# A change to a kernel

A Trainium2 kernel in raw Bass. Each change is traced through the code before it is run; then its result is given, and at the end why.

## The inputs

From the reference program:

~~~python
D_MODEL = 1024
BATCH = 1
SEQ = 256
DEPTH = 2
N_A_LAYERS = DEPTH // 2
N_B_LAYERS = DEPTH - N_A_LAYERS
N_DENSE = (DEPTH + 1) // 2
N_MOE = DEPTH // 2
HGRN_HEADS = 8
HGRN_HEAD_DIM = D_MODEL // HGRN_HEADS
HGRN_CHUNK = 64
NSA_HEADS = 16
NSA_KV_HEADS = 4
NSA_HPG = NSA_HEADS // NSA_KV_HEADS
NSA_HEAD_DIM = D_MODEL // NSA_HEADS
N_BRANCH = 3
CMP_BLOCK = 32
CMP_STRIDE = 16
CMP_HIDDEN = 256
SLC_BLOCK = 64
SLC_TOP = 16
WINDOW = 512
Q_BLOCK = 128
REL_BUCKETS = 32
REL_MAX_DIST = 2048
FFN_DIM = 2816
N_EXPERTS = 8
TOP_K = 2
EXPERT_DIM = 3584
NORM_EPS = 1e-6
NEG_INF = -1e30
FORCE_BONUS = 1e4
kernel_name = "hybrid_hgrn2_nsa_yoco_moe"
_drawn_inputs = setup_inputs
def setup_inputs(seed: int = 0) -> dict:
    key = jax.random.key(seed)
    ks = jax.random.split(key, 32)
    f32 = jnp.float32
    H, dh, G = NSA_HEADS, NSA_HEAD_DIM, NSA_KV_HEADS
    def nrm(k, shape, fan_in):
        return jax.random.normal(k, shape, f32) * fan_in ** -0.5
    def gain(k, shape):
        return 1.0 + 0.02 * jax.random.normal(k, shape, f32)
    return {
        'x': jax.random.normal(ks[0], (BATCH, SEQ, D_MODEL), f32),
        'norm_mix_g': gain(ks[1], (DEPTH, D_MODEL)),
        'norm_ffn_g': gain(ks[2], (DEPTH, D_MODEL)),
        'a_w_in': nrm(ks[3], (N_A_LAYERS, D_MODEL, 4 * D_MODEL), D_MODEL),
        'a_w_out': nrm(ks[4], (N_A_LAYERS, D_MODEL, D_MODEL), D_MODEL),
        'a_onorm_g': gain(ks[5], (N_A_LAYERS, HGRN_HEAD_DIM)),
        'lb_param': 0.1 * jax.random.normal(ks[6], (DEPTH, D_MODEL), f32),
        'kv_norm_g': gain(ks[7], (D_MODEL,)),
        'w_kv': nrm(ks[8], (D_MODEL, N_BRANCH * 2 * G * dh), D_MODEL),
        'k_norm_g': gain(ks[9], (N_BRANCH, dh)),
        'cmp_pos_k': 0.02 * jax.random.normal(ks[10], (CMP_BLOCK, dh), f32),
        'cmp_w1_k': nrm(ks[11], (CMP_BLOCK * dh, CMP_HIDDEN), CMP_BLOCK * dh),
        'cmp_w2_k': nrm(ks[12], (CMP_HIDDEN, dh), CMP_HIDDEN),
        'cmp_pos_v': 0.02 * jax.random.normal(ks[13], (CMP_BLOCK, dh), f32),
        'cmp_w1_v': nrm(ks[14], (CMP_BLOCK * dh, CMP_HIDDEN), CMP_BLOCK * dh),
        'cmp_w2_v': nrm(ks[15], (CMP_HIDDEN, dh), CMP_HIDDEN),
        'b_w_in': nrm(ks[16], (N_B_LAYERS, D_MODEL, H * dh + N_BRANCH * H), D_MODEL),
        'b_w_out': nrm(ks[17], (N_B_LAYERS, H * dh, D_MODEL), H * dh),
        'b_qnorm_g': gain(ks[18], (N_B_LAYERS, dh)),
        'rel_bias': 0.2 * jax.random.normal(ks[19], (REL_BUCKETS, H), f32),
        'ffn_w_gu': nrm(ks[20], (N_DENSE, D_MODEL, 2 * FFN_DIM), D_MODEL),
        'ffn_w_down': nrm(ks[21], (N_DENSE, FFN_DIM, D_MODEL), FFN_DIM),
        'moe_router': nrm(ks[22], (N_MOE, D_MODEL, N_EXPERTS), D_MODEL),
        'moe_w_gu': nrm(ks[23], (N_MOE, N_EXPERTS, D_MODEL, 2 * EXPERT_DIM), D_MODEL),
        'moe_w_down': nrm(ks[24], (N_MOE, N_EXPERTS, EXPERT_DIM, D_MODEL), EXPERT_DIM),
    }
def setup_inputs(seed=0):
    import zlib
    import numpy as np
    out = dict(_drawn_inputs(seed))
    spreads = {}
    factors = {'kv_norm_g': 5.87,
     'k_norm_g': 4.062,
     'cmp_pos_k': 22.76,
     'cmp_pos_v': 35.645,
     'b_qnorm_g': 3.703}
    for name, (base, spread) in spreads.items():
        noise = np.random.default_rng([zlib.crc32(name.encode()), seed]).standard_normal(out[name].shape)
        drawn = base * np.exp(spread * noise) if base else spread * noise
        out[name] = __import__('jax').numpy.asarray(drawn.astype(out[name].dtype))
    for name, factor in factors.items():
        out[name] = (out[name] * factor).astype(out[name].dtype)
    return out
~~~

## The kernel

This version passes the check below. Parts that the changes do not touch are left out, as marked.

~~~python
import math
from contextlib import ExitStack
import numpy as np
import concourse.bass as bass
from concourse import mybir
F32 = mybir.dt.float32
F32R = mybir.dt.float32r
I32 = mybir.dt.int32
U32 = mybir.dt.uint32
ALU = mybir.AluOpType
ACT = mybir.ActivationFunctionType
AX = mybir.AxisListType
P = 128
D = 1024
KC = D // P
T = 256
TT = T // P
BANKS = 8
RING, SLOT = 6, 2048
PAIRS = 3
HEADS_A = 8
CH = 32
NCH = T // CH
MID = CH // 2 - 1
FFN = 2816
FK = FFN // P
HB, G, HP, DH = 16, 4, 4, 64
ORDER = tuple(reversed(range(TT)))
CMP, STRIDE, HID = 32, 16, 256
NCMP = T // STRIDE - 1
# ... lines 31 to 33 left out
E, ED = 8, 3584
EK = ED // P
TILE = 96
# ... lines 37 to 65 stand in the diff
    d = np.maximum(dist, 0)
    exact = BUCKETS // 2
# ... lines 68 to 88 left out
    at, out = 0, {}
# ... lines 90 to 99 left out
ROW_MIX, ROW_FFN, ROW_KV, ROW_LB = 0, 2 * KC, 4 * KC, 5 * KC
ROW_O, ROW_Q, ROW_K, ROW_POS = 7 * KC, 7 * KC + 1, 7 * KC + 2, 7 * KC + 5
ROWS = ROW_POS + 2 * CMP * DH // P
# ... lines 103 to 106 left out
def job_table():
# ... lines 108 to 123 left out
    for tt in range(TT):
        for a in range(2):
            job(("A", tt, a))
    for tt in range(TT):
        for a in range(2):
            job(("KH", tt, a))
    for tt in range(TT):
# ... lines 131 to 166 left out
    for tt in ORDER:
# ... lines 168 to 182 left out
    for n in range(2):
        job(("gather", n), 6 + n)
    base, turns = list(used), {}
    def inner(name, bank):
# ... lines 187 to 200 stand in the diff
    names = [(n, b) for n in ("f", "i", "g", "q", "mixA") for b in range(4)]
    for j in range(FFN // 256 + 1):
        if j < FFN // 256:
            names += [("ga", j), ("up", j)]
# ... lines 205 to 219 left out
def trunk(nc, ins, out):
    J, JBASE, JTURN, JPER = job_table()
    HALVES, RAW, RAW_BASE, PAIR, PAIR_BASE = stream_table()
    CPOS, CWIDTH = layout(constants())
    ctx = ExitStack()
    with ctx:
        def sb(name, shape, dt=F32):
            return ctx.enter_context(nc.sbuf_tensor(name, shape, dt))
# ... lines 228 to 233 stand in the diff
            pass
        x_hi = sb("x_hi", [P, KC * T], F32R)
        x_lo = sb("x_lo", [P, KC * T], F32R)
        with nc.sbuf_tensor("silu_g", [P, KC, T], F32) as silu_g:
            pass
        hid = sb("hid", [P, 2, 2, 512], F32R)
        hT = sb("hT", [P, KC, T])
        xn = sb("xn", [P, KC, T])
        const = sb("const", [P, CWIDTH])
        cols = sb("cols", [P, ROWS])
        rstd = sb("rstd", [P, T])
# ... lines 245 to 250 stand in the diff
        arena = sb("arena", [P, AR])
        ps = ctx.enter_context(nc.psum_tensor("ps", [P, BANKS, 512], F32))
        scratch = nc.dram_tensor("bias_rows", (P, HB, T + P), F32, kind="Internal")
        rows_set = ctx.enter_context(nc.semaphore("rows_set"))
        item_rows = nc.dram_tensor("item_rows", (E + 2 * T // TILE, TILE, D), F32, kind="Internal")
        def K(name):
            at, n = CPOS[name]
            return const[:, at:at + n]
        def area(at, *shape, parts=P):
            n = int(np.prod(shape))
            assert at + n <= AR, (at, n)
            v = arena[0:parts, at:at + n]
            if len(shape) == 1:
                return v
            letters = "abcd"[:len(shape)]
            return v.rearrange(f"p ({' '.join(letters)}) -> p {' '.join(letters)}",
                               **{x: s for x, s in zip(letters[1:], shape[1:])})
# ... lines 268 to 314 left out
        RS = area(7360, TT * HB, 2)
# ... lines 316 to 331 stand in the diff
        first_row, second_row = area(7472, E), area(7480, E)
# ... lines 333 to 351 left out
        bank_full = [sem(f"bank_full{b}") for b in range(BANKS)]
        bank_free = [sem(f"bank_free{b}") for b in range(BANKS)]
        slot_ready = [sem(f"slot_ready{s}") for s in range(RING)]
# ... lines 355 to 357 left out
        rows_loaded, small_loaded = sem("rows_loaded"), sem("small_loaded")
        onehot_loaded, ones_row = sem("onehot_loaded"), sem("ones_row")
        eps_set = sem("eps_set")
        hi_ready = [sem(f"hi_ready{m}") for m in range(PAIRS)]
        lo_ready = [sem(f"lo_ready{m}") for m in range(PAIRS)]
        half_used, w1_used = sem("half_used"), sem("w1_used")
        x_hi_ready, x_lo_ready, hid_hi, hid_lo = sem("x_hi_ready"), sem("x_lo_ready"), sem("hid_hi"), sem("hid_lo")
# ... lines 365 to 378 left out
        keys_zero = sem("keys_zero")
        xkv_ready, shifted, keys_copied, rc_ready = sem("xkv_ready"), sem("shifted"), sem("keys_copied"), sem("rc_ready")
        gelu_ready, sq_b, rs_b, norm_b, gates_ready = [sem(n) for n in ("gelu_ready", "sq_b", "rs_b", "norm_b", "gates_ready")]
        pc_shift, pc_exp, pc_ready = sem("pc_shift"), sem("pc_exp"), sem("pc_ready")
        row_max, exp_done, weight_ready, p_ready, pv_done = [sem(n) for n in ("row_max", "exp_done", "weight_ready", "p_ready", "pv_done")]
        top_diff, top_exp, top_sig, mask_ready = sem("top_diff"), sem("top_exp"), sem("top_sig"), sem("mask_ready")
        router_scaled, tok_squared, tok_rstd_ready = sem("router_scaled"), sem("tok_squared"), sem("tok_rstd_ready")
# ... lines 386 to 392 stand in the diff
            if k:
# ... lines 394 to 399 left out
        def evacuated(eng, job):
            b, k = J[job]
            eng.wait_ge(bank_free[b], k + 1)
# ... lines 403 to 409 left out
        DN_ALONE = FFN // 256 - 1
# ... lines 411 to 414 left out
        SPLIT = [n for n in HALVES if n in PAIR]
        PAIR_USER = {m: [n for n in SPLIT if PAIR[n][0] == m] for m in range(PAIRS)}
        def make_hi(eng, name):
            src = raw_arrived(eng, name)
# ... lines 419 to 432 left out
        FIRST_FREE = sorted(range(PAIRS), key=lambda m: SPLIT.index(PAIR_USER[m][-1]))
        def users_done(eng, m):
            halves_used(eng, PAIR_USER[m][-1])
        def pair_ready(eng, name):
# ... lines 437 to 472 stand in the diff
            b, k = JTURN[name]
            return b, JBASE[b] + k + i * JPER[b]
        def state_read(eng, c):
            if (c + 1) % (NCH // TT) == 0:
                filled(eng, ("O", c // (NCH // TT), 1))
            else:
                eng.wait_ge(state_used, sum(x % (NCH // TT) != NCH // TT - 1 for x in range(1, c + 1)))
# ... lines 480 to 488 left out
        def _(sp):
# ... lines 490 to 504 left out
            def small_loads():
# ... lines 506 to 512 left out
                for half in range(2):
                    for at, src in ((ROW_Q, ins["b_qnorm_g"]), (ROW_K, ins["k_norm_g"])):
                        n = src.shape[0]
                        sp.dma_start(rows[at:at + n, DH * half:DH * half + DH], src).then_inc(rows_loaded, 16)
                row_load(ROW_POS, ins["cmp_pos_k"].rearrange("(a b) d -> a (b d)", b=2))
                row_load(ROW_POS + CMP // 2, ins["cmp_pos_v"].rearrange("(a b) d -> a (b d)", b=2))
                sp.dma_start(w_router[:, :, :], ins["moe_router"][0].rearrange("(k p) e -> p k e", p=P)).then_inc(small_loaded, 16)
                sp.dma_start(w_gate[:, :, :], ins["b_w_in"][0].rearrange("(k p) n -> p k n", p=P)[:, :, D:D + 3 * HB]).then_inc(small_loaded, 16)
                for s, n in enumerate(("cmp_w2_k", "cmp_w2_v")):
# ... lines 522 to 527 stand in the diff
                    small_loads()
                if n >= RING:
                    old = HALVES[n - RING]
                    slot_read(old)
                kind, c = name
# ... lines 533 to 538 left out
                elif kind in ("ga", "up"):
                    at = (FFN if kind == "up" else 0) + 256 * c
# ... lines 541 to 543 left out
                elif kind in ("kv0", "k", "v"):
                    at = 512 * c + (256 if kind == "v" else 0) if kind != "kv0" else 256 * c
# ... lines 546 to 548 left out
                elif kind == "w1":
                    w1 = ins["cmp_w1_k" if c < 2 else "cmp_w1_v"].rearrange("(a k p) n -> a p k n", a=2, p=P)
                    sp.dma_start(by_cols, w1[c % 2]).then_inc(slot_ready[s], 16)
                else:
                    sp.dma_start(by_cols, columns(w_out_b, 256 * c, 256)).then_inc(slot_ready[s], 16)
            evacuated(sp, ("down", 3))
            for n in range(E + 2 * T // TILE):
# ... lines 556 to 583 stand in the diff
            sp.wait_ge(routed, 1)
            n_items = sp.value_load(route[0:1, ITEMS:ITEMS + 1], min_val=E, max_val=ITEMS - 1)
            with sp.If(n_items > E):
# ... lines 587 to 595 stand in the diff
            sp.wait_ge(stored, 16 * TT)
        @block.gpsimd
        def _(pool):
# ... lines 599 to 624 left out
                pool.tensor_tensor(xn[:, 0:2, :], xn[:, 0:2, :], xn[:, 2:4, :], ALU.add).then_inc(squares_added, 1)
# ... lines 626 to 632 stand in the diff
            pool.wait_ge(router_scaled, 1)
            mix_gain = cols[:, ROW_MIX + KC:ROW_MIX + 2 * KC]
            pool.tensor_tensor(w_gate[:, :, :], w_gate[:, :, :], mix_gain.unsqueeze(2).to_broadcast([P, KC, 3 * HB]), ALU.mult).then_inc(gate_folded, 1)
# ... lines 636 to 644 left out
            for s in range(2):
                evacuated(pool, ("kv0", s))
                for par in range(2):
                    for gp in range(2):
                        dst = X2[DH * par:DH * par + DH, s, :, :].rearrange("p (j r) t -> p r j t", r=2)[:, gp, :, 0:T - par]
                        src = raw0[DH * gp:DH * gp + DH, 2 * s:2 * s + 2, par:T]
                        pool.dma_start(dst, src).then_inc(shifted, 16)
            low, high = slice(0, DH), slice(DH, P)
# ... lines 653 to 726 left out
            pool.tensor_tensor(tw[:, :, 2:3], tw[:, :, 2:3], tw_gap, ALU.subtract).then_inc(row_index, 1)
            pool.memset(spare, 0.0).then_inc(rows_free, 1)
            pool.wait_ge(rows_free, 1)
# ... lines 730 to 745 stand in the diff
                    pool.indirect_dma_start(picked_rows[tt][a], None, everything,
                                            bass.IndirectOffsetOnAxis(row_at[:, tt, a:a + 1], 0)).then_inc(rows_back[2 * tt + a], 16)
            with pool.Fori(0, n_before_last) as i:
                load_rows(i, item_rows.ap()[bass.ds(i + 1, 1)])
# ... lines 750 to 761 left out
        def _(act):
# ... lines 763 to 993 left out
            for half in range(2):
                if half:
                    heads_out(act, 3)
                for b in (2 * half, 2 * half + 1):
                    for n in (half, half + 2):
                        evacuated(act, ("OT", n))
                    x_hi_of((slice(512 * b, 512 * b + 512), OT[:, 2 * b:2 * b + 2, :].rearrange("p c t -> p (c t)")))
            refill_after(make_hi, act, ("mixB", 0))
            def token_squares(n):
                k = filled(act, ("htok", n))
# ... lines 1004 to 1017 stand in the diff
            act.wait_ge(tok_part_ready, 1)
            for tt in range(TT):
                act.activation(tok_rstd[:, tt:tt + 1], tok_ssq[:, 1, tt:tt + 1], ACT.Ln, bias=tok_part[:, tt:tt + 1], scale=1.0 / D).then_inc(act_step, 1)
            steps[0] += TT
            act.wait_ge(act_step, steps[0])
            act.activation(tok_rstd, tok_rstd, ACT.Exp, scale=-0.5).then_inc(tok_rstd_ready, 1)
# ... lines 1024 to 1073 stand in the diff
            def link(ins_):
# ... lines 1075 to 1077 left out
            dve.memset(eps[:, :], EPS).then_inc(eps_set, 1)
# ... lines 1079 to 1190 left out
            def residual(name):
                for b in range(4):
                    k = filled(dve, (name, b))
                    v = hT[:, 2 * b:2 * b + 2, :]
# ... lines 1195 to 1202 stand in the diff
                for b in range(4):
# ... lines 1204 to 1352 left out
            pv_release(dve, len(units) - 3)
# ... lines 1354 to 1365 stand in the diff
            for tt in range(TT):
# ... lines 1367 to 1386 left out
            dve.tensor_tensor(tw[:, :, 0:1], tw[:, :, 0:1], tok_rstd.unsqueeze(2), ALU.mult).then_inc(top_diff, 1)
            link(dve.memset(flag[:, 0:E], 1.0))
            for n in range(1, TURNS):
                link(dve.tensor_scalar(flag[:, E * n:E * n + E], cnt, float(TILE * n), None, ALU.is_gt))
            link(dve.tensor_tensor_scan(incl, K("ones")[:, 0:TURNS * E], flag, 0.0, ALU.mult, ALU.add))
# ... lines 1392 to 1401 stand in the diff
            dve.wait_ge(top_sig, 1)
            dve.tensor_tensor(tw[:, :, 2:3], tw[:, :, 0:1], tw[:, :, 1:2], ALU.mult).then_inc(top_sig, 1)
            for n in range(4):
                evacuated(dve, ("htok", n))
# ... lines 1406 to 1436 stand in the diff
                    dve.wait_ge(rows_back[2 * tt + a], 16)
# ... lines 1438 to 1446 left out
        def _(pe):
            ident, ones, halves = K("ident"), K("ones"), K("halves")
            def mm(o, w, x, start, stop, **kw):
                return pe.matmul(o, w, x, start=start, stop=stop, **kw)
# ... lines 1451 to 1550 left out
            for tt in range(TT):
# ... lines 1552 to 1558 left out
                for c in range(per):
# ... lines 1560 to 1568 left out
                    if gc >= 1:
                        for a in range(2):
                            evacuated(pe, ("U", gc - 1, a))
                        for h in range(HEADS_A):
                            b = banks[h // 4]
                            at = P * (h % 4) + CH * c
# ... lines 1575 to 1580 left out
            for b4 in range(4):
                pe.wait_ge(osq_ready, 4)
# ... lines 1583 to 1589 stand in the diff
                pe.wait_ge(hid_lo, j + 1)
                for k in range(2):
                    first, final = j == 0 and k == 0, j == FFN // 256 - 1 and k == 1
# ... lines 1593 to 1764 left out
            mm(ps[:, b, 2 * E:3 * E], ones, mask[:, 1, :], False, True, skip_group_check=True).then_inc(bank_full[b], 1)
            def gather(n):
                b = 6 + n
# ... lines 1768 to 1779 stand in the diff
            n_items = pe.value_load(route[0:1, ITEMS:ITEMS + 1], min_val=E, max_val=ITEMS - 1)
            with pe.Fori(0, n_items) as i:
                def free(name):
# ... lines 1783 to 1868 stand in the diff
    import concourse.bacc as _bacc
# ... lines 1870 to 1872 left out
    arrays, ins = {}, {}
# ... lines 1874 to 1876 left out
    for name, a in given.items():
        arrays[f"in_{name}"] = a
        ins[name] = nc.dram_tensor(f"in_{name}", a.shape, _mybir.dt.from_np(a.dtype), kind="ExternalInput").ap()
# ... lines 1880 to 1883 left out
~~~

## The check

Each version is built for the chip and then run in the instruction-level simulator with its race detector on. The run must end, and the outputs must be finite and agree with the reference within bounds. A version can fail by a data race, a semaphore race, a deadlock, NaN or inf, wrong values, a read of memory that it has not written, or a refusal by the build. The simulator fills memory that was never written with NaN and refuses most reads of bytes that still belong to an earlier tile.

## Change 1, to the kernel above

~~~diff
--- before.py
+++ after.py
@@ -37,29 +37,23 @@
 TURNS = -(-T // TILE)
 ITEMS = 16
 assert E + 2 * T // TILE < ITEMS and TURNS == 3
-WIDE = 1024
-WIDTHS = [WIDE] * (ED // WIDE) + [ED % WIDE]
-TILES = len(WIDTHS)
-BANKS_OF = [w // 512 for w in WIDTHS]
-GU_CHUNKS = [w * KC // SLOT for w in WIDTHS]
-DN_CHUNKS = [w * D // P // SLOT for w in WIDTHS]
-LAST = TILES - 1
-assert WIDTHS[LAST] == 512
-def tile_chunks(kind, j):
-    return [(kind, j, q) for q in range((DN_CHUNKS if kind == "dn" else GU_CHUNKS)[j])]
-ITEM = tile_chunks("gate", 0) + tile_chunks("up", 0)
-for _j in range(1, LAST):
-    ITEM += tile_chunks("gate", _j) + tile_chunks("dn", _j - 1) + tile_chunks("up", _j)
-ITEM += tile_chunks("gate", LAST) + tile_chunks("up", LAST) + tile_chunks("dn", LAST - 1) + tile_chunks("dn", LAST)
+GROUPS = TILE // 32
+WIDE = 1792
+TILES = ED // WIDE
+QUARTER = WIDE // 4
+ROWS_DN = WIDE // P
+PIECE = D // 4
+PIECES = WIDE // PIECE
+assert WIDE * TILES == ED and PIECE * PIECES == WIDE and ROWS_DN * D == KC * WIDE
+DEEP = 12
+def tile_chunks(kind, j, qs=range(KC)):
+    return [(kind, j, q) for q in qs]
+ITEM = tile_chunks("gate", 0) + tile_chunks("up", 0) + tile_chunks("gate", 1) + tile_chunks("dn", 0, range(KC // 2))
+ITEM += tile_chunks("up", 1) + tile_chunks("dn", 0, range(KC // 2, KC)) + tile_chunks("dn", 1)
 PER_ITEM = len(ITEM)
-HIDDEN = sum(BANKS_OF)
-TURN_AT = {("gate", j + 1, 1): j for j in range(LAST - 1)}
-TURN_AT[("gate", LAST, 1)] = LAST - 1
-TURN_AT[("dn", LAST - 1, 1)] = LAST
-GATHER_AT = {("dn", LAST - 1, 2): 0, ("dn", LAST - 1, 3): 1}
 LAG = 4
 KEPT = 6
-assert PER_ITEM % RING == 0 and PER_ITEM % PAIRS == 0
+assert PER_ITEM % DEEP == 0
 EPS = 1e-6
 HTOK = (4, 5, 0, 1)
 def bucket(dist):
@@ -187,14 +181,11 @@
         turns[name] = (bank, used[bank] - base[bank])
         used[bank] += 1
     for j in range(TILES):
-        for n in range(BANKS_OF[j]):
-            inner(("gate", j, n), n)
-            inner(("up", j, n), 2 + n)
-            inner(("hT", j, n), 6 + n if j < LAST else 7)
+        for a in range(GROUPS):
+            inner(("gate", j, a), a)
+            inner(("up", j, a), GROUPS + a)
     for b in range(2):
-        inner(("y", b), 4 + b)
-    for n in range(2):
-        inner(("gather", n), 6 + n)
+        inner(("y", b), 6 + b)
     per = [used[b] - base[b] for b in range(BANKS)]
     return jobs, base, turns, per
 def stream_table():
@@ -228,6 +219,8 @@
         def sem(name):
             return ctx.enter_context(nc.semaphore(name))
         ring = sb("ring", [P, RING, SLOT])
+        with nc.sbuf_tensor("more", [P, 2 * PAIRS, SLOT], F32) as more:
+            pass
         w_hi = sb("w_hi", [P, PAIRS, SLOT], F32R)
         w_lo = sb("w_lo", [P, PAIRS, SLOT], F32R)
         with nc.sbuf_tensor("between", [P, 2, KC * T], F32) as between:
@@ -245,6 +238,7 @@
         eps = sb("eps", [P, 1])
         w_router = sb("w_router", [P, KC, E])
         w_gate = sb("w_gate", [P, KC, 3 * HB])
+        x_gain = sb("x_gain", [P, KC])
         w2 = sb("w2", [P, 2, 2, 2, DH])
         tb = sb("tb", [BUCKETS + 1, HB])
         AR = 15500
@@ -316,16 +310,14 @@
         RW = area(7424, TT * HB, 2)
         PCT = area(7488, TT, 2, P, parts=ROWS_C)
         acc = area(2048, TT, D)
-        x_rows, item_x = area(0, TT, D), area(8000, D, parts=TILE)
+        x_rows, item_x = area(0, TT, D), area(8000, GROUPS, PIECE)
         squares = area(4096, 4, 512)
         tok_ssq, tok_rstd, tok_part = area(11122, 2, TT), area(11126, TT), area(11128, TT)
-        xg_hi = x_hi[:, 0:KC * TILE].rearrange("p (c t) -> p c t", c=KC)
-        xg_lo = x_lo[:, 0:KC * TILE].rearrange("p (c t) -> p c t", c=KC)
-        HM = area(4096, WIDE, parts=TILE)
-        SU = area(5120, WIDE, parts=TILE)
-        hid_wide = [hid[:, part, :, :].rearrange("p b n -> p (b n)") for part in range(2)]
-        hid_last = [v[:, KC * TILE:KC * TILE + 4 * TILE] for v in (x_hi, x_lo)]
-        yt = area(6144, D, parts=TILE)
+        XT = area(8768, GROUPS, KC, 32)
+        SU = area(4096, GROUPS, QUARTER)
+        HT = [between[:, j, 0:GROUPS * QUARTER].rearrange("p (a b t) -> p a b t", a=GROUPS, t=32) for j in range(TILES)]
+        yt = area(6144, GROUPS, PIECE)
+        x_mark = area(7536, 1)
         sel = area(7168, TT, TILE)
         picked_rows = [[area(11400 + 2048 * a + D * tt, D) for a in range(2)] for tt in range(TT)]
         at_row, row_hit = area(7424, TT, E), area(7440, TT, 2, E)
@@ -386,7 +378,9 @@
         tok_part_ready = sem("tok_part_ready")
         counted, routed = sem("counted"), sem("routed")
         row_index, rows_kept, rows_free, x_scattered, rows_back, combined = sem("row_index"), sem("rows_kept"), sem("rows_free"), sem("x_scattered"), [sem(f"rows_back{n}") for n in range(2 * TT)], sem("combined")
-        sel_ready, xg_hi_ready, x_rows_ready, item_x_in = [sem(n) for n in ("sel_ready", "xg_hi_ready", "x_rows_ready", "item_x_in")]
+        sel_ready, x_ready, x_rows_ready, item_x_in = [sem(n) for n in ("sel_ready", "x_ready", "x_rows_ready", "item_x_in")]
+        more_ready = [sem(f"more_ready{s}") for s in range(DEEP - RING)]
+        chunk_used, hidden_turned, x_turned = sem("chunk_used"), sem("hidden_turned"), sem("x_turned")
         stored = sem("stored")
         def free_bank(eng, job):
             b, k = J[job]
@@ -437,36 +431,26 @@
             m, k = PAIR[name]
             eng.wait_ge(lo_ready[m], k + 1)
             return w_hi[:, m, :], w_lo[:, m, :]
-        def item_arrived(eng, m, i):
-            eng.wait_ge(slot_ready[m % RING], 16 * (RAW_BASE[m % RING] + m // RING + 1) + i * (16 * PER_ITEM // RING))
-        def pair_count(m, i):
-            return PAIR_BASE[m % PAIRS] + m // PAIRS + i * (PER_ITEM // PAIRS)
-        FILLS = {}
-        for m, (kind, j, half) in enumerate(ITEM):
-            if half == GU_CHUNKS[j] - 1 and kind != "dn":
-                FILLS[m] = (kind, j, BANKS_OF[j] - 1)
+        def chunk_slot(m):
+            s = m % DEEP
+            if s < RING:
+                return ring[:, s, 0:WIDE], slot_ready[s], RAW_BASE[s]
+            s -= RING
+            return more[:, FIRST_FREE[s // 2] + PAIRS * (s % 2), 0:WIDE], more_ready[s], 0
+        def chunk_arrived(eng, m, i):
+            v, ready, before = chunk_slot(m)
+            eng.wait_ge(ready, 16 * (before + m // DEEP + 1) + i * (16 * PER_ITEM // DEEP))
+            return v
+        CHUNK_AT = {name: m for m, name in enumerate(ITEM)}
+        FILLS = {m: (kind, j, GROUPS - 1) for m, (kind, j, q) in enumerate(ITEM) if kind != "dn" and q == KC - 1}
         FILLS[PER_ITEM - 1] = ("y", 1)
         ALONE = [m for m in range(PER_ITEM) if m not in FILLS]
-        def item_half_used(eng, m, i):
+        def item_chunk_used(eng, m, i):
             if m in FILLS:
                 b, n = bank_count(FILLS[m], i)
                 eng.wait_ge(bank_full[b], n + 1)
             else:
-                eng.wait_ge(half_used, DN_ALONE + ALONE.index(m) + 1 + i * len(ALONE))
-        def item_hi(eng, m, i):
-            item_arrived(eng, m, i)
-            eng.activation(w_hi[:, m % PAIRS, :], ring[:, m % RING, :], ACT.Copy).then_inc(hi_ready[m % PAIRS], 1)
-        def item_lo(eng, m, i):
-            eng.wait_ge(hi_ready[m % PAIRS], pair_count(m, i) + 1)
-            eng.tensor_tensor(w_lo[:, m % PAIRS, :], ring[:, m % RING, :], w_hi[:, m % PAIRS, :].bitcast(F32),
-                              ALU.subtract).then_inc(lo_ready[m % PAIRS], 1)
-        def item_refill_hi(eng, m, i):
-            item_half_used(eng, m, i)
-            n = m + PAIRS
-            item_hi(eng, n % PER_ITEM, i + n // PER_ITEM)
-        def item_refill_lo(eng, m, i):
-            n = m + PAIRS
-            item_lo(eng, n % PER_ITEM, i + n // PER_ITEM)
+                eng.wait_ge(chunk_used, ALONE.index(m) + 1 + i * len(ALONE))
         def kept(eng, i):
             eng.wait_ge(rows_free, i + 1)
         def bank_count(name, i):
@@ -522,6 +506,7 @@
                     for twice in range(2):
                         sp.dma_start(w2[:, s, :, twice, :], ins[n].rearrange("(k p) d -> p k d", p=P)).then_inc(small_loaded, 16)
                 sp.dma_start(tb[0:BUCKETS, :], ins["rel_bias"]).then_inc(small_loaded, 16)
+                sp.dma_start(x_gain[:, :], ins["norm_ffn_g"][1].rearrange("(p k) -> p k", k=KC)).then_inc(small_loaded, 16)
             for n, name in enumerate(HALVES):
                 s, _k = RAW[name]
                 if n == PAIRS:
@@ -556,28 +541,27 @@
                 sp.dma_start(item_rows.ap()[n], hT[0:TILE, 0:KC // 2, :].rearrange("p c t -> p (c t)")).then_inc(rows_set, 16)
             e_gu, e_down = ins["moe_w_gu"][0], ins["moe_w_down"][0]
             def load_item(i, e, slot_free):
-                w_gu = e_gu[bass.ds(e, 1)].rearrange("o (k p) n -> p (o k) n", p=P)
-                w_dn = e_down[bass.ds(e, 1)].rearrange("o (c k p) n -> p (o c) k n", p=P, k=2)
-                for m, (kind, j, half) in enumerate(ITEM):
-                    s = m % RING
+                w_gu = e_gu[bass.ds(e, 1)].rearrange("o (p k) n -> p (o k) n", p=P)
+                w_dn = e_down[bass.ds(e, 1)].rearrange("o (j p r) d -> p (o j) (r d)", j=TILES, p=P)
+                for m, (kind, j, q) in enumerate(ITEM):
+                    v, ready, _before = chunk_slot(m)
                     slot_free(m, i)
                     if kind == "dn":
-                        sp.dma_start(ring[:, s, :].rearrange("p (k n) -> p k n", k=2),
-                                     w_dn[:, DN_CHUNKS[0] * j + half, :, :]).then_inc(slot_ready[s], 16)
+                        sp.dma_start(v, w_dn[:, j, WIDE * q:WIDE * q + WIDE]).then_inc(ready, 16)
                     else:
                         at = (ED if kind == "up" else 0) + WIDE * j
-                        n = SLOT // WIDTHS[j]
-                        sp.dma_start(ring[:, s, :].rearrange("p (k n) -> p k n", k=n),
-                                     w_gu[:, n * half:n * half + n, at:at + WIDTHS[j]]).then_inc(slot_ready[s], 16)
+                        sp.dma_start(v, w_gu[:, q, at:at + WIDE]).then_inc(ready, 16)
             def after_dense(m, i):
                 if m < RING:
                     old = [n for n in HALVES if RAW[n][0] == m][-1]
                     slot_read(old)
+                elif m < DEEP:
+                    users_done(sp, FIRST_FREE[(m - RING) // 2])
                 else:
-                    sp.wait_ge(lo_ready[(m - RING) % PAIRS], pair_count(m - RING, 0) + 1)
+                    item_chunk_used(sp, m - DEEP, 0)
             def after_item(m, i):
-                n, i = (m - RING, i) if m >= RING else (m - RING + PER_ITEM, i - 1)
-                sp.wait_ge(lo_ready[n % PAIRS], pair_count(n, i) + 1)
+                n, i = (m - DEEP, i) if m >= DEEP else (m - DEEP + PER_ITEM, i - 1)
+                item_chunk_used(sp, n, i)
             load_item(0, 0, after_dense)
             with sp.Fori(1, E) as i:
                 load_item(i, i, after_item)
@@ -587,9 +571,6 @@
                 with sp.Fori(E, n_items) as i:
                     e = sp.value_load(route[0:1, bass.ds(i, 1)], min_val=0, max_val=E - 1)
                     load_item(i, e, after_item)
-            for m in range(PAIRS):
-                after_item(m, n_items)
-                sp.dma_start(ring[:, m, 0:16], e_gu[0, 0:P, 0:16]).then_inc(slot_ready[m], 16)
             for tt in range(TT):
                 sp.wait_ge(combined, tt + 1)
                 sp.dma_start(out[0, P * tt:P * tt + P, :], acc[:, tt, :]).then_inc(stored, 16)
@@ -626,7 +607,7 @@
             evacuated(pool, ("mixA", 3))
             pool.dma_start(OH, ins["bias_onehot"]).then_inc(onehot_loaded, 16)
             add_squares(1)
-            pool.wait_ge(small_loaded, 16 * 7)
+            pool.wait_ge(small_loaded, 16 * 8)
             evacuated(pool, ("rows", 1))
             moe_gain = cols[:, ROW_FFN + KC:ROW_FFN + 2 * KC]
             pool.tensor_tensor(w_router[:, :, :], w_router[:, :, :], moe_gain.unsqueeze(2).to_broadcast([P, KC, E]), ALU.mult).then_inc(router_scaled, 1)
@@ -730,16 +711,19 @@
             n_before_last = pool.value_load(route[0:1, ITEMS + 1:ITEMS + 2], min_val=E - 1, max_val=E + 2 * T // TILE - 1)
             pool.wait_ge(x_scattered, 16 * 2 * TT)
             def load_rows(i, src):
-                for n in range(2):
-                    b, k = bank_count(("gather", n), i - 1)
-                    pool.wait_ge(bank_full[b], k + 1)
-                pool.dma_start(item_x, src.rearrange("o p d -> p (o d)")).then_inc(item_x_in, 16)
+                pool.wait_ge(x_ready, i + 1)
+                for n in range(4):
+                    pool.dma_start(item_x[32 * n:32 * n + 32, :, :],
+                                   src[:, :, PIECE * n:PIECE * n + PIECE].rearrange("o (a t) d -> t (o a) d", t=32)).then_inc(item_x_in, 16)
             def keep_rows(i):
                 for n in range(2):
                     b, k = bank_count(("y", n), i)
                     pool.wait_ge(bank_free[b], k + 1)
-                pool.dma_start(item_rows.ap()[bass.ds(i, 1)].rearrange("o p d -> p (o d)"), yt).then_inc(rows_kept, 16)
-                pool.wait_ge(rows_kept, i * 16 + 16)
+                rows_i = item_rows.ap()[bass.ds(i, 1)]
+                for n in range(4):
+                    pool.dma_start(rows_i[:, :, PIECE * n:PIECE * n + PIECE].rearrange("o (a t) d -> t (o a) d", t=32),
+                                   yt[32 * n:32 * n + 32, :, :]).then_inc(rows_kept, 16)
+                pool.wait_ge(rows_kept, i * 64 + 64)
                 pool.tensor_tensor(spare, spare, spare, ALU.add).then_inc(rows_free, 1)
             def rows_again(a):
                 for tt in range(TT):
@@ -1004,14 +988,9 @@
                 act.activation(squares[:, n, :], ps[:, k, :], ACT.Square, accum_out=tok_ssq[:, n % 2, n // 2:n // 2 + 1]).then_inc(tok_squared, 1)
             def tokens_copied(n):
                 act.activation(acc[:, n // 2, 512 * (n % 2):512 * (n % 2) + 512], ps[:, HTOK[n], :], ACT.Copy).then_inc(bank_free[HTOK[n]], 1)
-            for m in FIRST_FREE[0:2]:
-                users_done(act, m)
-                item_hi(act, m, 0)
             for n in (0, 2):
                 token_squares(n)
                 tokens_copied(n)
-            users_done(act, FIRST_FREE[2])
-            item_hi(act, FIRST_FREE[2], 0)
             for n in (1, 3):
                 token_squares(n)
             act.wait_ge(tok_squared, 4)
@@ -1024,50 +1003,33 @@
             tokens_copied(3)
             act.wait_ge(top_diff, 1)
             act.activation(tw[:, :, 0:1], tw[:, :, 0:1], ACT.Exp, scale=-1.0).then_inc(top_exp, 1)
-            def gathered_hi(n):
-                for c in range(4):
-                    at = ROW_FFN + KC + 4 * n + c
-                    last = act.activation(xg_hi[:, 4 * n + c, :], ps[:, 6 + n, TILE * c:TILE * c + TILE], ACT.Copy, scale=cols[:, at:at + 1])
-                last.then_inc(xg_hi_ready, 1)
+            act.wait_ge(small_loaded, 16 * 8)
             for n in range(2):
                 filled(act, ("gather", n))
-                gathered_hi(n)
+                for m in range(4):
+                    c = 4 * n + m
+                    last = act.activation(XT[:, :, c, :], ps[:, 6 + n, TILE * m:TILE * m + TILE].rearrange("p (a t) -> p a t", a=GROUPS),
+                                          ACT.Copy, scale=x_gain[:, c:c + 1])
+                last.then_inc(bank_free[6 + n], 1)
+            act.activation(x_mark, eps[:, :], ACT.Copy).then_inc(x_ready, 1)
             act.preload_act_table_set("silu_and_others")
             act.wait_ge(counted, 1)
             n_items = act.value_load(route[0:1, ITEMS:ITEMS + 1], min_val=E, max_val=ITEMS - 1)
             with act.Fori(0, n_items) as i:
-                def hidden_hi(j):
-                    for n in range(BANKS_OF[j]):
-                        b, k = bank_count(("hT", j, n), i)
+                for j in range(TILES):
+                    if j:
+                        act.wait_ge(hidden_turned, i * TILES + j)
+                    for a in range(GROUPS):
+                        b, k = bank_count(("gate", j, a), i)
                         act.wait_ge(bank_full[b], k + 1)
-                        dst = hid_wide[0][:, 4 * TILE * n:4 * TILE * n + 4 * TILE] if j < LAST else hid_last[0]
-                        act.activation(dst, ps[:, b, 0:4 * TILE], ACT.Copy).then_inc(hid_hi, 1)
-                for m, (kind, j, half) in enumerate(ITEM):
-                    if m == PER_ITEM - 1:
-                        for n in range(2):
-                            b, k = bank_count(("y", n), i)
-                            act.wait_ge(bank_full[b], k + 1)
-                            if n == 0:
-                                kept(act, i)
-                            act.activation(yt[:, 512 * n:512 * n + 512], ps[0:TILE, b, :], ACT.Copy).then_inc(bank_free[b], 1)
-                    item_refill_hi(act, m, i)
-                    if kind == "gate" and half == GU_CHUNKS[j] - 1:
-                        for n in range(BANKS_OF[j]):
-                            b, k = bank_count(("gate", j, n), i)
-                            act.wait_ge(bank_full[b], k + 1)
-                            if j:
-                                bu, ku = bank_count(("up", j - 1, n), i)
-                            else:
-                                bu, ku = bank_count(("up", max(t for t in range(TILES) if BANKS_OF[t] > n), n), i - 1)
-                            act.wait_ge(bank_free[bu], ku + 1)
-                            act.activation(SU[:, 512 * n:512 * n + 512], ps[0:TILE, b, :], ACT.Silu).then_inc(bank_free[b], 1)
-                    if ITEM[m] in TURN_AT:
-                        hidden_hi(TURN_AT[ITEM[m]])
-                    if ITEM[m] in GATHER_AT:
-                        n = GATHER_AT[ITEM[m]]
-                        b, k = bank_count(("gather", n), i)
-                        act.wait_ge(bank_full[b], k + 1)
-                        gathered_hi(n)
+                        act.activation(SU[:, a, :], ps[:, b, 0:QUARTER], ACT.Silu).then_inc(bank_free[b], 1)
+                for n in range(2):
+                    b, k = bank_count(("y", n), i)
+                    act.wait_ge(bank_full[b], k + 1)
+                    if n == 0:
+                        kept(act, i)
+                    groups = slice(0, 2) if n == 0 else slice(2, GROUPS)
+                    act.activation(yt[:, groups, :], ps[:, b, 0:PIECE * (2 - n)].rearrange("p (a d) -> p a d", d=PIECE), ACT.Copy).then_inc(bank_free[b], 1)
         @block.vector
         def _(dve):
             steps = [0]
@@ -1195,8 +1157,6 @@
                     dve.tensor_tensor(v, v, ps[:, k, :].rearrange("p (c t) -> p c t", c=2), ALU.add).then_inc(bank_free[k], 1)
                     if (name, b) in PAIR and (name, b) != ("mixA", 3):
                         refill(make_lo, dve, (name, b))
-                    if name == "mixB" and b in (1, 2):
-                        item_lo(dve, FIRST_FREE[b - 1], 0)
                     if name == "mixB" and b == 2:
                         dve.wait_ge(tok_squared, 2)
                         dve.tensor_scalar(tok_part, tok_ssq[:, 0, :], 1.0 / D, EPS, ALU.mult, ALU.add).then_inc(tok_part_ready, 1)
@@ -1354,12 +1314,6 @@
             input_lo(OT)
             dve.wait_ge(rows_set, 16 * (E + 2 * T // TILE))
             residual("mixB")
-            def gathered_lo(n):
-                for c in range(4):
-                    at = ROW_FFN + KC + 4 * n + c
-                    last = dve.scalar_tensor_tensor(xg_lo[:, 4 * n + c, :], ps[:, 6 + n, TILE * c:TILE * c + TILE], cols[:, at:at + 1],
-                                                    xg_hi[:, 4 * n + c, :].bitcast(F32), ALU.mult, ALU.subtract)
-                last.then_inc(bank_free[6 + n], 1)
             k = filled(dve, ("logits",))
             dve.tensor_copy(lg, ps[:, k, 0:TT * E].rearrange("p (a e) -> p a e", a=TT)).then_inc(bank_free[k], 1)
             evacuated(dve, ("logits",))
@@ -1392,10 +1346,6 @@
             link(dve.tensor_scalar(cnt[:, 0:1], incl[:, TURNS * E - 1:TURNS * E], -1.0, None, ALU.add))
             dve.tensor_copy(route[:, ITEMS + 1:ITEMS + 2], cnt[:, 0:1])
             dve.tensor_copy(route[:, ITEMS:ITEMS + 1], incl[:, TURNS * E - 1:TURNS * E]).then_inc(counted, 1)
-            item_lo(dve, FIRST_FREE[2], 0)
-            for n in range(2):
-                dve.wait_ge(xg_hi_ready, n + 1)
-                gathered_lo(n)
             dve.wait_ge(top_exp, 1)
             link(dve.tensor_scalar(tw[:, :, 1:2], tw[:, :, 0:1], 1.0, None, ALU.add))
             dve.reciprocal(tw[:, :, 1:2], tw[:, :, 1:2]).then_inc(top_sig, 1)
@@ -1406,31 +1356,24 @@
             dve.wait_ge(counted, 1)
             n_items = dve.value_load(route[0:1, ITEMS:ITEMS + 1], min_val=E, max_val=ITEMS - 1)
             with dve.Fori(0, n_items) as i:
-                def hidden_lo(j):
-                    for n in range(BANKS_OF[j]):
-                        b, k = bank_count(("hT", j, n), i)
-                        dve.wait_ge(hid_hi, FFN // 256 + i * HIDDEN + sum(BANKS_OF[:j]) + n + 1)
-                        dst, hi = (v[:, 4 * TILE * n:4 * TILE * n + 4 * TILE] for v in (hid_wide[1], hid_wide[0])) if j < LAST else (hid_last[1], hid_last[0])
-                        dve.tensor_tensor(dst, ps[:, b, 0:4 * TILE], hi.bitcast(F32), ALU.subtract).then_inc(bank_free[b], 1)
-                def hidden_product(j):
-                    for n in range(BANKS_OF[j]):
-                        b, k = bank_count(("gate", j, n), i)
+                for j in range(TILES):
+                    for a in range(GROUPS):
+                        b, k = bank_count(("gate", j, a), i)
                         dve.wait_ge(bank_free[b], k + 1)
-                        b, k = bank_count(("up", j, n), i)
+                        b, k = bank_count(("up", j, a), i)
                         dve.wait_ge(bank_full[b], k + 1)
-                        bh, kh = bank_count(("hT", j - 1, n), i) if j else bank_count(("hT", LAST, 0), i - 1)
-                        dve.wait_ge(bank_full[bh], kh + 1)
-                        dve.tensor_tensor(HM[:, 512 * n:512 * n + 512], SU[:, 512 * n:512 * n + 512], ps[0:TILE, b, :], ALU.mult).then_inc(bank_free[b], 1)
-                for m, (kind, j, half) in enumerate(ITEM):
-                    if kind == "up" and half == GU_CHUNKS[j] - 1:
-                        hidden_product(j)
-                    item_refill_lo(dve, m, i)
-                    if ITEM[m] in TURN_AT:
-                        hidden_lo(TURN_AT[ITEM[m]])
-                    if ITEM[m] in GATHER_AT:
-                        n = GATHER_AT[ITEM[m]]
-                        dve.wait_ge(xg_hi_ready, 2 * i + n + 3)
-                        gathered_lo(n)
+                        dve.tensor_tensor(SU[:, a, :], SU[:, a, :], ps[:, b, 0:QUARTER], ALU.mult).then_inc(bank_free[b], 1)
+                    for a in range(GROUPS):
+                        b, k = bank_count(("up", j, a), i)
+                        dve.wait_ge(bank_free[b], k + 1)
+                        last = dve.transpose(HT[j][:, a, :, :], SU[:, a, :].rearrange("p (f b) -> p b f", f=32))
+                    last.then_inc(hidden_turned, 1)
+                dve.wait_ge(item_x_in, i * 64 + 64)
+                for a in range(GROUPS):
+                    last = dve.transpose(XT[:, a, :, :], item_x[:, a, :].rearrange("p (f c) -> p c f", f=32))
+                last.then_inc(x_turned, 1)
+                dve.wait_ge(x_turned, i + 1)
+                dve.tensor_tensor(XT, XT, x_gain[:, :].unsqueeze(1).unsqueeze(3).to_broadcast([P, GROUPS, KC, 32]), ALU.mult).then_inc(x_ready, 1)
             dve.wait_ge(row_index, 2)
             for a in range(2):
                 for tt in range(TT):
@@ -1583,7 +1526,7 @@
                 b = free_bank(pe, ("osum", b4))
                 mm(ps[:, b, :].rearrange("p (h a t) -> p h a t", h=2, a=TT), ones, OSQ.rearrange("p a h t -> p h a t")[:, 2 * b4:2 * b4 + 2], True, True).then_inc(bank_full[b], 1)
             dense("mixA")
-            pe.wait_ge(small_loaded, 16 * 7)
+            pe.wait_ge(small_loaded, 16 * 8)
             pe.wait_ge(ones_row, 1)
             def down(j):
                 pair = pair_ready(pe, ("dn", j))
@@ -1768,12 +1711,12 @@
                 for m in range(4):
                     d = 4 * n + m
                     for tt in range(TT):
-                        last = mm(ps[:, b, TILE * m:TILE * m + TILE], acc[:, tt, P * d:P * d + P], sel[:, tt, :], tt == 0, tt == TT - 1)
+                        last = mm(ps[:, b, TILE * m:TILE * m + TILE], acc[:, tt, :].rearrange("p (f c) -> p c f", c=KC)[:, d, :], sel[:, tt, :], tt == 0, tt == TT - 1)
                 last.then_inc(bank_full[b], 1)
             pe.wait_ge(sel_ready, 2)
+            for n in range(4):
+                evacuated(pe, ("htok", n))
             for n in range(2):
-                evacuated(pe, ("htok", n))
-                evacuated(pe, ("htok", n + 2))
                 free_bank(pe, ("gather", n))
                 gather(n)
             pe.wait_ge(counted, 1)
@@ -1783,86 +1726,44 @@
                     b, k = bank_count(name, i)
                     pe.wait_ge(bank_free[b], k)
                     return b
-                def out_of_psum(name):
-                    b, k = bank_count(name, i)
-                    pe.wait_ge(bank_free[b], k + 1)
-                def high(m):
-                    pe.wait_ge(hi_ready[m % PAIRS], pair_count(m, i) + 1)
-                    return w_hi[:, m % PAIRS, :]
-                def low(m):
-                    pe.wait_ge(lo_ready[m % PAIRS], pair_count(m, i) + 1)
-                    return w_lo[:, m % PAIRS, :]
-                for n in range(2):
-                    pe.wait_ge(bank_free[6 + n], JBASE[6 + n] + i * JPER[6 + n])
-                def turned_hidden(j):
-                    for n in range(BANKS_OF[j]):
-                        out_of_psum(("up", j, n))
-                        b = free(("hT", j, n))
-                        for c in range(4):
-                            at = 512 * n + P * c
-                            last = pe.transpose(ps[:, b, TILE * c:TILE * c + TILE], HM[:, at:at + P], ident[0:TILE, 0:TILE])
-                        last.then_inc(bank_full[b], 1)
-                def down_chunk(m, j, q):
-                    wh = high(m)
+                def input_chunk(m, kind, j, c):
+                    w = chunk_arrived(pe, m, i)
+                    for a in range(GROUPS):
+                        b = free((kind, j, a)) if c == 0 else JTURN[(kind, j, a)][0]
+                        for n in range(4):
+                            last = mm(ps[32 * n:32 * n + 32, b, 0:QUARTER], XT[:, a, c, :], w[:, QUARTER * n:QUARTER * n + QUARTER],
+                                      c == 0, c == KC - 1)
+                        if c == KC - 1:
+                            last.then_inc(bank_full[b], 1)
+                    if m not in FILLS:
+                        last.then_inc(chunk_used, 1)
+                def down_row(j, r):
+                    first, final = j == 0 and r == 0, j == TILES - 1 and r == ROWS_DN - 1
+                    for a in range(GROUPS):
+                        b = JTURN[("y", a // 2)][0]
+                        if first and a % 2 == 0:
+                            free(("y", a // 2))
+                        at = PIECE * (a % 2)
+                        for n in range(4):
+                            q, piece = divmod(4 * r + n, PIECES)
+                            w = chunk_slot(CHUNK_AT[("dn", j, q)])[0]
+                            last = mm(ps[32 * n:32 * n + 32, b, at:at + PIECE], HT[j][:, a, r, :], w[:, PIECE * piece:PIECE * piece + PIECE],
+                                      first and a % 2 == 0, final, skip_group_check=True)
+                        if final and a:
+                            last.then_inc(bank_full[b], 1)
+                    if not final and any((4 * r + n) % PIECES == PIECES - 1 for n in range(4)):
+                        last.then_inc(chunk_used, 1)
+                pe.wait_ge(x_ready, i + 1)
+                for m, (kind, j, q) in enumerate(ITEM):
+                    if kind != "dn":
+                        input_chunk(m, kind, j, q)
+                        continue
                     if q == 0:
-                        for n in range(BANKS_OF[j]):
-                            out_of_psum(("hT", j, n))
-                        if j == 0:
-                            for n in range(2):
-                                free(("y", n))
-                    hidden = hid_wide if j < LAST else hid_last
-                    for c in (2 * q, 2 * q + 1):
-                        for part in range(2):
-                            for n in range(2):
-                                b = JTURN[("y", n)][0]
-                                at = D * (c % 2) + 512 * n
-                                mm(ps[0:TILE, b, :], hidden[part][:, TILE * c:TILE * c + TILE], wh[:, at:at + 512],
-                                   j == 0 and c == 0 and part == 0, False)
-                    wl = low(m)
-                    for c in (2 * q, 2 * q + 1):
-                        for n in range(2):
-                            b = JTURN[("y", n)][0]
-                            at = D * (c % 2) + 512 * n
-                            final = j == LAST and c == 4 * BANKS_OF[j] - 1
-                            last = mm(ps[0:TILE, b, :], hidden[0][:, TILE * c:TILE * c + TILE], wl[:, at:at + 512], False, final)
-                            if final:
-                                last.then_inc(bank_full[b], 1)
-                    return last
-                def input_chunk(m, kind, j, q):
-                    wh = high(m)
-                    banks = [free((kind, j, n)) if q == 0 else JTURN[(kind, j, n)][0] for n in range(BANKS_OF[j])]
-                    width, ks = WIDTHS[j], SLOT // WIDTHS[j]
-                    for k in range(ks):
-                        for part, x in enumerate((xg_hi, xg_lo)):
-                            for n, b in enumerate(banks):
-                                mm(ps[0:TILE, b, :], x[:, ks * q + k, :], wh[:, width * k + 512 * n:width * k + 512 * n + 512],
-                                   q == 0 and k == 0 and part == 0, False)
-                    wl = low(m)
-                    for k in range(ks):
-                        for n, b in enumerate(banks):
-                            final = q == GU_CHUNKS[j] - 1 and k == ks - 1
-                            last = mm(ps[0:TILE, b, :], xg_hi[:, ks * q + k, :], wl[:, width * k + 512 * n:width * k + 512 * n + 512], False, final)
-                            if final:
-                                last.then_inc(bank_full[b], 1)
-                    return last
-                for m, (kind, j, half) in enumerate(ITEM):
-                    if kind == "dn":
-                        last = down_chunk(m, j, half)
-                    else:
-                        last = input_chunk(m, kind, j, half)
-                    if m in ALONE:
-                        last.then_inc(half_used, 1)
-                    if ITEM[m] in TURN_AT:
-                        turned_hidden(TURN_AT[ITEM[m]])
-                    if ITEM[m] in GATHER_AT:
-                        n = GATHER_AT[ITEM[m]]
-                        if n == 0:
-                            pe.wait_ge(item_x_in, i * 16 + 16)
-                        b = free(("gather", n))
-                        for c in range(4):
-                            at = P * (4 * n + c)
-                            last = pe.transpose(ps[:, b, TILE * c:TILE * c + TILE], item_x[:, at:at + P], ident[0:TILE, 0:TILE])
-                        last.then_inc(bank_full[b], 1)
+                        pe.wait_ge(hidden_turned, i * TILES + j + 1)
+                    chunk_arrived(pe, m, i)
+                    for r in range(ROWS_DN):
+                        if (4 * r + 3) // PIECES == q:
+                            down_row(j, r)
 _OUT = (1, T, D)
 def kernel(**inputs):
     import numpy as _np
~~~

### Trace

1. The diff in order, with no judgement yet.
- Constants: GROUPS=3, WIDE=1792, TILES=2, QUARTER=448, ROWS_DN=14, PIECE=256, PIECES=7, DEEP=12, new ITEM.
- Job turns: gate in banks 0-2, up in 3-5, y in 6-7; the per-item gather turns go.
- SBUF: `more` over w_hi/w_lo, `x_gain`, new arena views XT, SU, yt, item_x, x_mark, and HT over `between`.
- Semaphores: x_ready, more_ready, chunk_used, hidden_turned, x_turned.
- SP: x_gain load, new weight layouts, slot waits; trailing dummy loads removed.
- Pool: four-piece row loads and stores; small_loaded threshold 8.
- ACT: first XT copy, Silu, yt copies. DVE: product, 32x32 transposes, gain. PE: strided gather, column-tiled fp32 matmuls.

2. ITEM has 8+8+8+4+8+4+8 = 48 chunks, and 48 % 12 = 0. `ROWS_DN * D` = 14336 = 8*1792, so both asserts hold. Slots 0-5 are the ring. Slots 6-11 are `more[:, FIRST_FREE[s // 2] + PAIRS * (s % 2)]`, that is, w_hi or w_lo of one pair. `more` holds 6*2048 floats, exactly w_hi plus w_lo allocated after it is released.

3. Can SP overwrite a dense pair still in use? For m=6..11, `users_done(sp, FIRST_FREE[(m - RING) // 2])` waits for the pair's last PE user. ACT and DVE writes and the low-part read precede that user. For m=0..5, `slot_read(old)` covers the ring. This closes.

4. Slot counts: each slot is filled four times per item, 64 units. `16 * (before + m // DEEP + 1) + i * 64` gives 16, 32, 48, 64 above the base for item 0, and 80 for the first of item 1. more_ready starts with before=0.

5. Does chunk_used rise in ALONE order? FILLS holds gate0 q7, up0 q7, gate1 q7, up1 q7 and the last chunk, so ALONE has 43. A down row r covers pieces 4r..4r+3 and runs at q=(4r+3)//7. q=0 runs r=0; q=1 runs 1 and 2; q=2 runs 3 and 4; q=3 runs 5 and 6. Chunk ends 6, 13, 20, 27 fall in rows 1, 3, 5, 6, so four increments come before up1. Ends 34, 41, 48, 55 fall in rows 8, 10, 12, 13. For j=1 row 13 is `final` and signals through bank_full[7]. The total is 28 input + 8 + 7 = 43. A row at q reads only chunks q-1 and q, both arrived. The order agrees.

6. Is the refill wait circular? Chunk m+12 waits for chunk m; PE needs at most two adjacent down chunks. after_item maps m=0 to chunk 36 of item i-1, which finishes without item i's loads. No cycle.

7. Gate layout: XT partition p, index c is feature 8p+c; the weight view `(p k) n` gives row 8p+q. Output partition 32n+t, column q is hidden 448n+q. The transpose view `(f b) -> p b f` with f=32 puts 14f+b of quarter n at partition 32n+f, that is, hidden 14p+b. `o (j p r) d` gives row 1792j+14p+r. They agree.

8. Down layout: offset 1024r+256n is piece 4r+n, divmod 7. Output partition 32n+t holds feature 256n+d of token 32a+t. ACT copies groups 0-1 from 512 columns of bank 6 and group 2 from 256 of bank 7. The four DMAs map this back. On reload the view `(f c) -> p c f` gives feature 256n+8f+c = 8(32n+f)+c, matching XT. The first gather's strided acc columns f*8+d agree as well, and x_gain is `(p k)`.

9. Does a start flag wipe a partial sum? The Trainium skill's PSUM page says a first matmul clears bits over its bank times the quadrants it writes. Gate outputs at partitions 32n occupy separate quadrants. For y in bank 6, a=0 starts all four quadrants, then a=1 with start False finds clear bits on columns 256-511 and overwrites. a=2 starts bank 7. Column tiles may share a bank. Final increments come at a=1 (bank 6) and a=2 (bank 7); 448 and 256 columns fit.

10. Bank counts: banks 0-5 turn twice per item and 6-7 once. ACT frees gate and y, DVE frees up, and PE's `free` waits for the previous turn. The gather jobs are freed once each by ACT after four reads, as DVE did. Nobody reads a bank before its full signal, so no bank conflict appears.

11. SU: for j=1 ACT waits `hidden_turned` at 2i+1. For j=0 of item i there is no such wait. Is DVE still transposing j=1 of item i-1? ACT waits bank_full of gate0 item i; PE issued that after dn1 of item i-1, for which it waited hidden_turned at 2i. Closed. DVE's product waits ACT's gate free, and its transposes wait its own up frees. In the arena SU (4096..5440) lies inside `squares`, written earlier by ACT itself.

12. HT: DVE overwrites HT[j] after up(j) of item i is full; PE's dn(j) of item i-1 comes earlier and matmuls complete in order. At item 0 the bytes are x_hi/x_lo, whose last readers (mixB) precede. PE reads HT at hidden_turned 2i+j+1.

13. XT: DVE writes after up1 a=2 is full, the last XT reader. `x_turned` orders transposes before the gain product. PE of item i+1 waits x_ready i+2: one from ACT plus i+1 from DVE. DVE's first increment cannot precede ACT's, since PE waits for x_ready 1. Does DVE read x_gain unloaded? It has no direct wait, but ACT and PE waited small_loaded at 128 and DVE follows both.

14. item_x: load i waits x_ready i+1, after DVE's read of the former rows. Four DMAs give 64, matching `i * 64 + 64`; rows_kept likewise. The last item's load is in unprinted lines; the old PE wait needed one every item too. yt is guarded by `kept` and both bank_free waits.

15. The small loads number w_router, w_gate, four w2, tb and x_gain: 8*16 = 128. Three printed waits use it; any other is unprinted. For the strided gather PE waits all four htok releases, which covers all acc halves.

16. Legality: fp32 meets fp32 in each matmul. The gain product has three free dimensions. The VectorE page allows 32x32 block transposes; the skill does not say whether the builder takes this permuted 3-D view. XT's 9024..9536 and x_mark at 7536 may meet unprinted views: 7536 lies in PCT, an attention buffer. SBUF grows only by x_gain; CWIDTH is unprinted, so no total forms.

17. No printed line yields a fault. The riskiest new access is PE's read of pair memory as `more`, closed by `users_done` and more_ready; next is the SU reuse across items, closed by PE's hidden_turned wait. Residual doubt rests on hidden arena tenants and the transpose views. The forecast is a pass.

Verdict before the run: it passes the check (chance of passing: 77 in 100).

### Result

The version passed the check. It also gave the right result on a Trainium2 chip.

## Why change 1 passed

A near version failed with a data race:

~~~text
RaceCondition: Single-core race (core 0)
READ(arena) without proper synchronization with prior op WRITE(arena) which is Activation instruction #355, but this READ is only synchronized with Activation instructions through #354.
Prior Instruction I-2337 : ACT Activation out=[dt.float32@arena_set+3584:[[15500, 128], [1, 512]]] in=[dt.float32@ps_set+512:[[4096, 128], [1, 512]], 0, 1, 0] func=ActivationFunctionType.Copy  update:S[bank_free1]++1
[cut]
~~~

From that version to this one:

~~~diff
--- before.py
+++ after.py
@@ -1715,7 +1715,7 @@
                 last.then_inc(bank_full[b], 1)
             pe.wait_ge(sel_ready, 2)
+            for n in range(4):
+                evacuated(pe, ("htok", n))
             for n in range(2):
-                evacuated(pe, ("htok", n))
-                evacuated(pe, ("htok", n + 2))
                 free_bank(pe, ("gather", n))
                 gather(n)
~~~

The easiest place to break is the first gather. Its stationary operand is now `acc[:, tt, :].rearrange("p (f c) -> p c f", c=KC)[:, d, :]`, which is columns 8f+d with f from 0 to 127. Every `d` therefore touches both 512-column halves of a token tile. The old slice `P * d:P * d + P` kept `gather(0)` in columns 0 to 511, written by `tokens_copied(0)` and `tokens_copied(2)`, so waiting for `n` and `n + 2` was enough in the kernel before the change.

The near version kept those paired waits, so its `gather(0)` had no wait of its own on copies 1 and 3. The message's write at arena 3584 is 2048 + 1024 + 512, that is `acc` tile 1, second half. Its source, PSUM element 512, is bank 1, which is `HTOK[3]`, and it updates `bank_free1`. This is `tokens_copied(3)`. The read is cut off; it is likely a matmul of `gather(0)`.

In this version `for n in range(4): evacuated(pe, ("htok", n))` stands before both gathers, so all four halves are ordered before any strided read. The deciding rule comes from the code and the message: a reader must be ordered after every earlier writer of the bytes that its pattern covers. The change passed in the simulator and gave the right result on the chip.

The trace in hindsight. The forecast was right. Step 15 decided it with "PE waits all four htok releases, which covers all acc halves", after step 8 had set out the columns f*8+d. Step 17 ranked `more` and SU as the riskiest places and left out this read, although step 15 had closed it. The pass settles, for the build and the simulator, the doubts of step 16 about the permuted transpose views and unprinted arena tenants. It also settles those of steps 14 and 15 about the unprinted last load and any other `small_loaded` wait. Those steps rested on left-out lines.

To carry over. When a reader's slice changes from contiguous to strided, list which producers wrote the bytes the new pattern spans, and check that its waits cover all of them before the first read, not only those the old slice needed.
